# A change to a kernel

A Trainium2 kernel in raw Bass. Each change is traced through the code before it is run; then its result is given, and at the end why.

## The inputs

From the reference program:

~~~python
D_MODEL = 1024
BATCH = 1
SEQ = 256
DEPTH = 1
MLA_HEADS = 8
MLA_Q_RANK = 384
MLA_KV_RANK = 256
MLA_NOPE = 64
MLA_ROPE = 32
MLA_V = 64
MLA_SCALE = 1.0 / math.sqrt(MLA_NOPE + MLA_ROPE)
ROPE_THETA = 10000.0
FOX_HEADS = 8
FOX_DIM = 64
FOX_SCALE = 1.0 / math.sqrt(FOX_DIM)
D_FF = 2816
CONV_WIDTH = 3
BLOCK_Q = 128
EPS = 1e-6
N_ADA = 6
IN_SPLITS = (
    MLA_Q_RANK,
    MLA_KV_RANK,
    MLA_ROPE,
    FOX_HEADS * FOX_DIM,
    FOX_HEADS * FOX_DIM,
    FOX_HEADS * FOX_DIM,
    FOX_HEADS,
    D_MODEL,
    D_MODEL,
)
D_IN = sum(IN_SPLITS)
IN_OFFSETS = tuple(int(v) for v in np.cumsum(IN_SPLITS)[:-1])
D_MIX = D_MODEL
D_CONV = D_MIX // 2
D_ATTN = D_MIX - D_CONV
CONV_GROUPS = 8
HEAD_DIM = 64
V_DIM = 2 * HEAD_DIM
N_HEADS = D_ATTN // V_DIM
Q_WIDTH = N_HEADS * 2 * HEAD_DIM
D_IN_2 = 3 * D_CONV + 2 * Q_WIDTH + N_HEADS * V_DIM
Q_BLOCK = 128
N_EXPERT_GROUPS = 4
EXPERTS_PER_GROUP = 8
TOP_K = 2
D_EXPERT = D_MODEL // 2
_drawn_inputs = setup_inputs
def setup_inputs(seed=0):
    out = dict(first_inputs(seed))
    for name, value in second_inputs(seed + 1).items():
        if name != "x":
            out[name + "_2"] = value
    return out
def setup_inputs(seed=0):
    import zlib
    import numpy as np
    out = dict(_drawn_inputs(seed))
    spreads = {}
    factors = {'q_norm_g': 3.365,
     'kv_norm_g': 2.671,
     'conv_b': 3.641,
     'q_norm_g_2': 2.728,
     'k_norm_g_2': 3.502,
     'lambda_k2_2': 3.998,
     'conv_out_g_2': 11.115,
     'attn_subln_g_2': 12.358,
     'ffn_norm_g_2': 5.17}
    for name, (base, spread) in spreads.items():
        noise = np.random.default_rng([zlib.crc32(name.encode()), seed]).standard_normal(out[name].shape)
        drawn = base * np.exp(spread * noise) if base else spread * noise
        out[name] = __import__('jax').numpy.asarray(drawn.astype(out[name].dtype))
    for name, factor in factors.items():
        out[name] = (out[name] * factor).astype(out[name].dtype)
    return out
~~~

## The kernel

This version passes the check below. Parts that the changes do not touch are left out, as marked.

~~~python
import math
from contextlib import ExitStack
import numpy as np
import concourse.bass as bass
from concourse import mybir
F32 = mybir.dt.float32
F32R = mybir.dt.float32r
I32 = mybir.dt.int32
ALU = mybir.AluOpType
ACT = mybir.ActivationFunctionType
AX_X = mybir.AxisListType.X
P = 128
SEQ = 256
TT = SEQ // P
# ... lines 15 to 41 left out
FIRST_BANKS = (3, 1, 6, 7)
# ... lines 43 to 47 left out
Y_PASS = 4 * PAIRS + 2
# ... lines 49 to 153 left out
def two_pi_parts():
    parts, rest = [], 2 * math.pi
    for _ in range(3):
# ... lines 157 to 161 left out
def build(nc, t, out):
    ctx = ExitStack()
    sems = {}
    def S(name):
        if name not in sems:
            sems[name] = ctx.enter_context(nc.semaphore(name))
        return sems[name]
    def sb(name, shape, dt=F32):
        return ctx.enter_context(nc.sbuf_tensor(name, shape, dt))
    with ctx:
        ps = ctx.enter_context(nc.psum_tensor("ps", [P, 8, 512], F32))
# ... lines 173 to 212 left out
        ident = sb("ident", [P, P])
        tri_ones = sb("tri_ones", [P, 2 * P])
        tri, ones = tri_ones[:, 0:P], tri_ones[:, P:2 * P]
# ... lines 216 to 296 left out
        lsel, oh1, oh2, etmp, l2 = (rt(TT, EPG) for _ in range(5))
        m1, m2, wm, w1, w2 = (rt(TT) for _ in range(5))
# ... lines 299 to 316 left out
        hnH = aH[:, 0:8, :].rearrange("p a b -> p (a b)").rearrange("p (t d) -> p t d", t=TT)
        hnL = aL[:, 0:8, :].rearrange("p a b -> p (a b)").rearrange("p (t d) -> p t d", t=TT)
# ... lines 319 to 326 left out
        items, n_chunk, base_loaded, _ = dense_items()
# ... lines 328 to 362 left out
        def _(sp):
# ... lines 364 to 414 left out
            for i in range(6):
                tt, cs = i % 2, (slice(0, 512), slice(512, 768), slice(768, 1024))[i // 2]
                sp.wait_ge(S("y_sum"), n * Y_PASS + max(i - 1, 0))
# ... lines 418 to 420 left out
        def _(pool):
# ... lines 422 to 429 left out
            link(nc.gpsimd.memset(ident[:], 0.0))
            link(nc.gpsimd.affine_select(out=ident[:], in_=ident[:], compare_op=ALU.not_equal, fill=1.0, base=0,
# ... lines 432 to 475 left out
        def _(act):
# ... lines 477 to 788 left out
            for i in range(4):
# ... lines 790 to 792 left out
                nc.scalar.activation(hnH[:, tt, cs], ps[:, 4 + 2 * tt + hf, :], ACT.Copy).then_inc(S("hn_high"), 1)
                nc.scalar.activation(y_tok[tt][:, cs], ps[:, 4 + 2 * tt + hf, :], ACT.Copy).then_inc(S("y_sum"), 1)
            act.wait_ge(S("y_sum"), 4)
# ... lines 796 to 799 left out
            def gather_out(turn, i, bank):
                act.wait_ge(S("gathered"), turn * 4 + (i + 1))
                for kk in range(2):
                    g2 = ROW["ffn_g2"] + 2 * i + kk
                    ins = nc.scalar.activation(xg[:, 2 * i + kk, :], ps[:, bank, SEQ * kk:SEQ * kk + SEQ], ACT.Copy,
# ... lines 805 to 815 left out
            with act.Fori(0, n) as p:
                for i in range(4):
                    gather_out(p * TURNS, i, FIRST_BANKS[i])
# ... lines 819 to 861 left out
        def _(pe):
            def mm(o_, l, r, start, stop):
                return nc.tensor.matmul(o_, l, r, start=start, stop=stop, skip_group_check=True)
            def chunk(name, ci, xh, xl, by_token, banks=None, first=True, last=True, ready=None, between=None):
# ... lines 866 to 871 left out
                for kk in range(kn):
                    k = k0 + kk
                    if kk and between is not None:
# ... lines 875 to 877 left out
                    st, sp_ = first and k == 0, last and k == it["kn"] - 1
                    h = wh[:, c % CHUNKS, kk * n:(kk + 1) * n]
                    l = wl[:, c % CHUNKS, kk * n:(kk + 1) * n]
                    if by_token:
                        for tt in range(TT):
                            ts = slice(tt * P, tt * P + P)
                            o_ = ps[:, b0 + tt, 0:n]
                            mm(o_, xh[:, k, ts], h, st, False)
                            mm(o_, xl[:, k, ts], h, False, False)
                            ins = mm(o_, xh[:, k, ts], l, False, sp_)
                    else:
                        for m in range(n // P):
                            cs = slice(m * P, m * P + P)
                            o_ = ps[:, b0 + m // 2, 256 * (m % 2):256 * (m % 2) + 256]
                            mm(o_, h[:, cs], xh[:, k, :], st and m % 2 == 0, False)
                            mm(o_, h[:, cs], xl[:, k, :], False, False)
                            ins = mm(o_, l[:, cs], xh[:, k, :], False, sp_)
                ins.then_inc(S("chunk_used"), 1)
            def linear(name, xh, xl, by_token, banks=None, first=True, last=True, ready=None):
                for ci in range(len(IT[name]["chunks"])):
                    chunk(name, ci, xh, xl, by_token, banks, first, last, ready)
            def ada_part(third, i):
# ... lines 900 to 902 left out
                for kk in range(2):
                    k = 2 * i + kk
                    for q in range(4):
                        ins = mm(ps[32 * q:32 * q + 1, 7, :], cact[:, k:k + 1], w[:, kk, 512 * q:512 * q + 512],
                                 k == 0, k == KD - 1)
                ins.then_inc(S("ada_used"), 1)
            def ada_cols(name, c0):
# ... lines 910 to 912 left out
                for kk in range(it["kn"]):
                    k = it["srcs"][0][1] + kk
                    n = it["n"] // 4
                    for q in range(4):
                        ins = mm(ps[32 * q:32 * q + 1, 7, c0:c0 + n], cact[:, k:k + 1], w[:, kk, n * q:n * q + n],
                                 k == 0, k == KD - 1)
                ins.then_inc(S("ada_used"), 1)
            def turn_cols(i, c0, n):
                pe.wait_ge(S("ada_row"), i)
                for c in range(c0, c0 + n, P):
                    ins = nc.tensor.transpose(ps[:, 6, c:c + P], ada_row[:, c:c + P], ident[:])
                ins.then_inc(S("ada_turned"), 1)
            def ada_turn(n):
                pe.wait_ge(S("ada_row"), n)
                for s in range(4):
                    ins = nc.tensor.transpose(ps[:, 6, s * P:s * P + P], ada_row[:, s * P:s * P + P], ident[:])
                ins.then_inc(S("ada_turned"), 1)
            def norm_totals(n, bank, k0=0, k1=KD):
                rows_n = 2 if n == 2 else 1
                for k in range(k0, k1):
                    pe.wait_ge(S("norm_sq"), SQ_BASE[n] + k + 1)
                    for tt in range(TT):
                        ins = mm(ps[:, bank, rows_n * tt:rows_n * tt + rows_n], n_sq[:, k, tt * P:tt * P + P],
                                 gain_sq[:, k, :] if n == 2 else ones[:, 0:1], k == 0 and tt == 0, k == KD - 1)
                if k1 == KD:
                    ins.then_inc(S("norm_sum"), 1)
            def norm_spread(ready, count, src, bank, c0=0):
                pe.wait_ge(S(ready), count)
                for tt in range(TT):
                    ins = mm(ps[:, bank, c0 + tt * P:c0 + tt * P + P], src[:, tt:tt + 1].to_broadcast([P, P]), ident[:],
# ... lines 943 to 946 left out
            for k in range(KD):
                ins = mm(ps[:, 2 + k // 4, P * (k % 4):P * (k % 4) + P], cact[:, k:k + 1].to_broadcast([P, P]), ident[:],
# ... lines 949 to 955 left out
            def keep_warm(n):
                for _ in range(n):
                    mm(ps[:, IT["cq"]["acc"], 0:P], ones, ident[:], True, True)
# ... lines 959 to 979 left out
            for j in range(5):
                for tt in range(TT):
                    src = cqkv[:, tt, j * P:j * P + P]
                    ins = nc.tensor.transpose(ps[:, 4 + j // 2, 256 * (j % 2) + P * tt:256 * (j % 2) + P * tt + P], src, ident[:])
# ... lines 984 to 991 left out
            mm(ps[:, 6, 264:272], ones, logf[:, 0, :], False, False)
# ... lines 993 to 1009 left out
            for i in range(4):
                for src, bank, sem, free in ((q_tok, 4, "q_turned", "qT_out"), (k_tok, 6, "k_turned", "kT_out")):
                    if i >= 2:
                        pe.wait_ge(S(free), i - 1)
                    for hh in range(2):
                        for tt in range(TT):
                            c0 = 256 * hh + P * tt
                            ins = nc.tensor.transpose(ps[0:QK, bank + i % 2, c0:c0 + P], src[:, tt, 2 * i + hh, :], ident[:])
                    ins.then_inc(S(sem), 1)
            def fox_scores(a):
                if a >= 2:
                    pe.wait_ge(S("att_in"), a)
                for tt, (c0, n) in enumerate(((0, P), (P, 2 * P))):
# ... lines 1023 to 1025 left out
                    for i in range(2):
                        r = slice(64 * i, 64 * i + HEADS)
                        ins = mm(ps[:, 2 + i, c0:c0 + n], ident[r, 64 * i + a + i:64 * i + a + i + 1].to_broadcast([HEADS, P]),
# ... lines 1029 to 1040 left out
            def turn(a):
# ... lines 1042 to 1044 left out
                for i, c0 in enumerate((0, P, 2 * P)):
                    ins = nc.tensor.transpose(ps[:, 4, i * P:i * P + P], prob_of(a)[:, c0:c0 + P], ident[:])
# ... lines 1047 to 1098 left out
            for m in range(4):
                o_ = ps[:, it["acc"] + m // 2, 256 * (m % 2):256 * (m % 2) + 256]
                for kk in range(2):
                    h = wh[:, c % CHUNKS, kk * it["n"] + m * P:kk * it["n"] + m * P + P]
                    l = wl[:, c % CHUNKS, kk * it["n"] + m * P:kk * it["n"] + m * P + P]
                    mm(o_, h, hH[:, 6 + kk, :], False, False)
                    mm(o_, h, hL[:, 6 + kk, :], False, False)
                    ins = mm(o_, l, hH[:, 6 + kk, :], False, kk == 1)
# ... lines 1107 to 1129 left out
            for m in range(KD):
                o_ = ps[:, 4 + m // 2, 256 * (m % 2):256 * (m % 2) + 256]
                for kk in range(2):
                    h = wh[:, (it["c0"] + kk) % CHUNKS, m * P:m * P + P]
                    l = wl[:, (it["c0"] + kk) % CHUNKS, m * P:m * P + P]
                    mm(o_, h, aH[:, 8 + kk, :], False, False)
                    mm(o_, h, aL[:, 8 + kk, :], False, False)
                    ins = mm(o_, l, aH[:, 8 + kk, :], False, kk == 1)
# ... lines 1138 to 1157 left out
            def turn_in(src, bank, sem):
                for i in range(2):
                    for hh in range(2):
                        for tt in range(TT):
                            h = 2 * i + hh
                            ins = nc.tensor.transpose(ps[:, bank + i, 256 * hh + P * tt:256 * hh + P * tt + P],
                                                      src[:, tt, h * P:h * P + P], ident[:])
# ... lines 1165 to 1168 left out
            mm(ps[:, 0, 0:2], ones, lam[:, 0:2], True, True).then_inc(S("lam_steps"), 1)
# ... lines 1170 to 1186 left out
            def turn2(h):
# ... lines 1188 to 1190 left out
                for i, c0 in enumerate((0, P, 2 * P)):
                    ins = nc.tensor.transpose(ps[:, 4, i * P:i * P + P], prob_of(N1 + 2 * h)[:, c0:c0 + P], ident[:])
                ins.then_inc(S("diff_turned"), 1)
            def turn_o2(h):
# ... lines 1195 to 1197 left out
                for tt in range(TT):
                    ins = nc.tensor.transpose(ps[:, 5 - h % 2, P * tt:P * tt + P], o2[:, tt, h * P:h * P + P], ident[:])
# ... lines 1200 to 1223 left out
            pe.wait_ge(S("cg_out"), 2)
            chunk("bg", 0, hH, hL, False)
            values2(1)
            scores2(3)
            chunk("bg", 1, hH, hL, False)
            turn2(2)
            turn_o2(0)
            chunk("bg", 2, hH, hL, False)
            values2(2)
            turn2(3)
            chunk("bg", 3, hH, hL, False)
            values2(3)
            turn_o2(1)
            pe.wait_ge(S("att_in"), N1 + N2)
            it = IT["w2o_attn"]
            c = it["c0"]
            pe.wait_ge(S("chunk_low"), c + 1)
            pe.wait_ge(S("mix_low"), 1)
            for m in (4, 5, 6, 7, 0, 1, 2, 3):
                if m == 0:
                    pe.wait_ge(S("cy_ready"), 2)
                cs = slice(m * P, m * P + P)
                o_ = ps[:, m // 2, 256 * (m % 2):256 * (m % 2) + 256]
                mm(o_, wh[:, c % CHUNKS, cs], aH[:, 4, :], m % 2 == 0, False)
                mm(o_, wh[:, c % CHUNKS, cs], aL[:, 4, :], False, False)
                ins = mm(o_, wl[:, c % CHUNKS, cs], aH[:, 4, :], False, False)
            ins.then_inc(S("chunk_used"), 1)
            o_in = ("mix_low", [1, 2, 3, 4])
            turn_o2(2)
            chunk("w2o_attn", 1, aH[:, 4:8], aL[:, 4:8], False, 0, True, False, o_in)
            pe.wait_ge(S("cv_sq"), 1)
            pe.wait_ge(S("o2_out"), 3)
            for tt in range(TT):
                for m in range(4):
                    c0 = 8 * tt + 2 * m
                    ins = mm(ps[:, 6, c0:c0 + 2], csq[:, m, tt * P:tt * P + P], half_ind[:], tt == 0 and m == 0, True)
            ins.then_inc(S("cv_sum"), 1)
            turn_o2(3)
            chunk("w2o_attn", 2, aH[:, 4:8], aL[:, 4:8], False, 0, True, False, o_in)
            pe.wait_ge(S("cv_rstd"), 1)
            for m in range(4):
                for tt in range(TT):
                    for g in range(2):
                        c0 = 8 * tt + 2 * m + g
                        ins = mm(ps[64 * g:64 * g + 64, 6 + m // 2, 256 * (m % 2) + P * tt:256 * (m % 2) + P * tt + P],
                                 rstd[:, c0:c0 + 1].to_broadcast([P, 64]), ident[:], tt == 0 and m % 2 == 0, True)
            ins.then_inc(S("cv_bc"), 1)
            chunk("w2o_attn", 3, aH[:, 4:8], aL[:, 4:8], False, 0, True, False, o_in)
            for ci in range(3):
                chunk("w2o_conv", ci, aH, aL, False, 0, False, True, ("mix_low", [5, 6, 7, 8]))
            def router(k):
                pe.wait_ge(S("xT_ready"), XT_BASE[4] + max(k + 1, 2))
                for tt in range(TT):
                    ins = mm(lg[:, tt, :], xT[:, k, tt * P:tt * P + P], wr[:, k, :], k == 0 and tt == 0, k == KD - 1)
                return ins
            def turn_res(i):
                hf, tt = divmod(i, 2)
                for j in range(4):
                    ins = nc.tensor.transpose(ps[:, 4 + 2 * tt + hf, j * P:j * P + P],
                                              xT[:, 4 * hf + j, tt * P:tt * P + P], ident[:])
                ins.then_inc(S("res_turned"), 1)
            pe.wait_ge(S("router_scaled"), 1)
            pe.wait_ge(S("mixF"), 4)
            it = IT["w2o_conv"]
            c = it["c0"] + 3
            pe.wait_ge(S("chunk_low"), c + 1)
            pe.wait_ge(S("mix_low"), 8)
            for m in range(KD):
                cs = slice(m * P, m * P + P)
                o_ = ps[:, m // 2, 256 * (m % 2):256 * (m % 2) + 256]
                mm(o_, wh[:, c % CHUNKS, cs], aH[:, 3, :], False, False)
                mm(o_, wh[:, c % CHUNKS, cs], aL[:, 3, :], False, False)
                ins = mm(o_, wl[:, c % CHUNKS, cs], aH[:, 3, :], False, True)
                if m % 2:
                    ins.then_inc(S("chunk_used" if m == KD - 1 else "w2o_bank"), 1)
                if m in (3, 5):
                    router(m - 3)
                    router(m - 2)
            for k in range(4, KD):
                ins = router(k)
# ... lines 1304 to 1309 stand in the diff
            mm(ps[:, 2, 32:64], ones_r, s0, False, False)
# ... lines 1311 to 1325 stand in the diff
                    mm(ps[:, 5, 256:259], pick[:, tt, P * r:P * r + P], comb[:, tt, pair, :], tt == 0, tt == TT - 1)
                for tt in range(TT):
                    ins = nc.tensor.transpose(ps[:, 5, P * tt:P * tt + P], pick[:, tt, P * r:P * r + P], ident[:])
                ins.then_inc(S("pick_turned"), 1)
            def gate_or_up(p, part, q):
                for half in range(2):
                    u = GATE_AT[q] + 2 * part + half
                    pe.wait_ge(*unit_loaded(u, p))
                    w = unit(u)
                    for kk in range(4):
                        k = 4 * half + kk
                        if part == 0 and q % 2 == 0 and k % 2 == 0:
                            pe.wait_ge(S("xg_out"), p * (4 * TURNS) + (2 * q + k // 2 + 1))
                        for j in range(2):
                            c0 = 64 * (2 * (q % 2) + j)
                            ins = mm(ps[64 * j:64 * j + 64, part, :], xg[:, k, c0:c0 + 64],
                                     w[:, 2048 * j + 512 * kk:2048 * j + 512 * kk + 512], k == 0, k == KD - 1)
                    ins.then_inc(S("unit_used"), 1)
            def down(p, q, hf, bank):
                pe.wait_ge(*unit_loaded(DOWN_AT[q] + hf, p))
                w = unit(DOWN_AT[q] + hf)
                for k in range(4):
                    for j in range(2):
                        ins = mm(ps[64 * j:64 * j + 64, bank, :], eactT[:, k, 64 * j:64 * j + 64],
                                 w[:, 2048 * j + 512 * k:2048 * j + 512 * k + 512], k == 0, k == 3)
                ins.then_inc(S("unit_used"), 1)
            def put(q, tt, c0, n, bank):
                r = slice(P * tt, P * tt + P)
                mm(ps[:, bank, 0:n], pickT[:, q % 2, r], eH[:, c0:c0 + n], True, False)
                mm(ps[:, bank, 0:n], pickT[:, q % 2, r], eL[:, c0:c0 + n], False, True).then_inc(S("e_put"), 1)
            def puts(p, q):
                pe.wait_ge(S("pickT_out"), p * PAIRS + (q + 1))
                if q:
                    pe.wait_ge(S("y_sum"), p * Y_PASS + (4 * q + 4))
                for hf in range(2):
                    pe.wait_ge(S("e_low"), p * E_PASS + (2 * q + hf + 1))
                    for tt in range(TT):
                        put(q, tt, 512 * hf, 512, (3, 6, 4, 7)[2 * hf + tt])
            def turn_act(p, q):
                pe.wait_ge(S("e_act"), p * PAIRS + (q + 1))
                for f in range(4):
                    ins = nc.tensor.transpose(ps[:, 2, f * P:f * P + P], eact[:, f * P:f * P + P], ident[:])
                ins.then_inc(S("e_turned"), 1)
            pe.wait_ge(S("npass_ready"), 1)
# ... lines 1370 to 1379 stand in the diff
                    y_sum = p * Y_PASS + (4 * q - 4)
                    gathers = q % 2 and q < PAIRS - 1
                    def next_slots():
                        pe.wait_ge(S("pickT_out"), pair + 1)
                        slots_of(parity if q % 2 else (q // 2) % 2, 1 - q % 2, q + 1)
                    if q == 1:
                        pe.wait_ge(S("e_silu"), pair)
                    gate_or_up(p, 0, q)
                    if q == 0:
                        pe.wait_ge(S("sel"), 2)
                        slots_of(0, 0, 0)
                    elif q == 1:
                        turn_act(p, 0)
                        pe.wait_ge(S("pickT_out"), pair)
                        slots_of(0, 1, 1)
                    else:
                        puts(p, q - 2)
                    gate_or_up(p, 1, q)
                    if gathers:
                        pe.wait_ge(S("pick_half"), turn * 2 + 2)
                        for i in range(2):
                            if q > 1:
                                pe.wait_ge(S("y_sum"), y_sum + (2 * i + 2))
                            gather(parity, i, 6 + i)
                    if q:
                        pe.wait_ge(S("e_actT"), pair)
                        for hf in range(2):
                            if q > 1:
                                pe.wait_ge(S("y_sum"), y_sum + (2 * hf + 1))
                            down(p, q - 1, hf, 3 + hf)
                            if hf == 0 and q < PAIRS - 1:
                                next_slots()
                            if gathers:
                                pe.wait_ge(S("xg_out"), turn * 4 + (hf + 1))
                                gather(parity, 2 + hf, 6 + hf)
                        turn_act(p, q)
                puts(p, PAIRS - 2)
                pe.wait_ge(S("e_actT"), p * PAIRS + PAIRS)
                down(p, PAIRS - 1, 0, 0)
                for quarter in range(2):
                    if quarter == 0:
                        pe.wait_ge(*unit_loaded(PER_PASS - 1, p))
                    else:
                        pe.wait_ge(S("quarter_loaded"), p * 16 + 16)
                    w = unit(PER_PASS - 1)[:, 2048 * quarter:2048 * quarter + 2048]
                    for k in range(4):
                        for j in range(2):
                            ins = mm(ps[64 * j:64 * j + 64, 1 + quarter, 0:256], eactT[:, k, 64 * j:64 * j + 64],
                                     w[:, 1024 * j + 256 * k:1024 * j + 256 * k + 256], k == 0, k == 3)
                    ins.then_inc(S("unit_used" if quarter else "quarter_done"), 1)
                    if quarter == 0:
                        pe.wait_ge(S("e_low"), p * E_PASS + (2 * PAIRS - 1))
                        pe.wait_ge(S("pickT_out"), p * PAIRS + PAIRS)
                        pe.wait_ge(S("y_sum"), p * Y_PASS + (4 * PAIRS))
                        for tt in range(TT):
                            put(PAIRS - 1, tt, 0, 512, 3 + tt)
                for quarter in range(2):
                    pe.wait_ge(S("e_low"), p * E_PASS + (2 * PAIRS + quarter))
                    for tt in range(TT):
                        put(PAIRS - 1, tt, 512 + 256 * quarter, 256, (6, 7, 0, 5)[2 * quarter + tt])
                pe.wait_ge(S("y_sum"), p * Y_PASS + (Y_PASS + 4))
        @block.vector
        def _(dve):
            chain = [0]
            V = nc.vector
            def link(ins):
                chain[0] += 1
                ins.then_inc(S("dve_chain"), 1)
                dve.wait_ge(S("dve_chain"), chain[0])
            def split(name, a=0, b=None):
                it = IT[name]
                for ci in range(a, len(it["chunks"]) if b is None else b):
                    c = it["c0"] + ci
                    dve.wait_ge(S("chunk_high"), c + 1)
                    src, n = raw_chunk(it, ci)
                    V.tensor_tensor(wl[:, c % CHUNKS, 0:n], src, wh[:, c % CHUNKS, 0:n].bitcast(F32), ALU.subtract)\
                        .then_inc(S("chunk_low"), 1)
            def done(name):
                dve.wait_ge(S("chunk_used"), IT[name]["c1"])
            def mean_sq(dst, src, width, sem):
                V.tensor_scalar(dst, src, 1.0 / width, EPS, ALU.mult, ALU.add).then_inc(S(sem), 1)
            def norm_mean(n, count, bank):
                rows_n = 2 if n == 2 else 1
                dve.wait_ge(S("norm_sum"), count)
                cols = ps[:, bank, 0:rows_n * TT].rearrange("p (t r) -> p r t", t=TT)
# ... lines 1465 to 1929 left out
                                ps[:, IT["cg"]["acc"] + i, :].rearrange("p (a b) -> p a b", a=2),
                                cz[:, 2 * i:2 * i + 2, :], ALU.mult).then_inc(S("cg_out"), 1)
            logits_in(N1 + 4)
            logits_in(N1 + 5)
            mean_o2(0)
            split("bg", 2, 3)
            scale_o2(0)
            diffs(2)
            logits_in(N1 + 6)
            logits_in(N1 + 7)
            mean_o2(1)
            split("bg", 3)
            scale_o2(1)
            diffs(3)
            taps(1)
            low_o2(0)
            split("w2o_attn", 0, 1)
            taps(2)
            done("bg")
            for i in range(2):
                v = cy[:, 2 * i:2 * i + 2, :]
                V.tensor_tensor(v, v, ps[:, IT["bg"]["acc"] + i, :].rearrange("p (a b) -> p a b", a=2), ALU.mult)\
                    .then_inc(S("cy_ready"), 1)
            mean_o2(2)
            split("w2o_attn", 1, 2)
            low_o2(1)
            scale_o2(2)
            mean_o2(3)
            split("w2o_attn", 2, 3)
            low_o2(2)
            scale_o2(3)
            dve.wait_ge(S("cv_sum"), 1)
            mean_sq_of(ms, ps[:, 6, :], 8, D_CONV // 8, "cv_ms")
            split("w2o_attn", 3)
            low_o2(3)
            split("w2o_conv", 0, 2)
            dve.wait_ge(S("cv_bc"), 1)
            for m in range(4):
                V.scalar_tensor_tensor(out=cy[:, m, :], in0=cy[:, m, :],
                                       scalar=colT[:, ROW["conv_out_g2"] + m:ROW["conv_out_g2"] + m + 1],
                                       in1=ps[:, 6 + m // 2, 256 * (m % 2):256 * (m % 2) + 256],
                                       op0=ALU.mult, op1=ALU.mult).then_inc(S("mixF"), 1)
            for m in range(4):
                dve.wait_ge(S("mix_high"), N_HEADS2 + m + 1)
                V.tensor_tensor(aL[:, m, :], cy[:, m, :], aH[:, m, :].bitcast(F32), ALU.subtract).then_inc(S("mix_low"), 1)
            split("w2o_conv", 2)
            V.tensor_copy(eL[:, 640:640 + 2 * P], tri_ones[:]).then_inc(S("mixF"), 1)
            for m in range(KD):
                if m == KD - 2:
                    done("w2o_conv")
                elif m % 2 == 0:
                    dve.wait_ge(S("w2o_bank"), m // 2 + 1)
                V.tensor_tensor(xT[:, m, :], ps[:, m // 2, 256 * (m % 2):256 * (m % 2) + 256], xT[:, m, :], ALU.add)\
                    .then_inc(S("xT_ready"), 1)
            def low_tokens(i):
                hf, tt = divmod(i, 2)
                cs = slice(512 * hf, 512 * hf + 512)
                dve.wait_ge(S("hn_high"), i + 1)
                dve.wait_ge(S("y_sum"), i + 1)
                V.tensor_tensor(hnL[:, tt, cs], y_tok[tt][:, cs], hnH[:, tt, cs].bitcast(F32), ALU.subtract)\
                    .then_inc(S("hn_low"), 1)
            gl = lg[:, :, 0:GROUPS]
            def wide(v, n):
                return v.unsqueeze(2).to_broadcast([P, TT, n])
            dve.wait_ge(S("logits"), 1)
            link(V.tensor_reduce(gmax, gl, AX_X, ALU.max))
            link(V.tensor_tensor(gtmp, gl, wide(gmax, GROUPS), ALU.is_equal))
            link(V.tensor_tensor(gtmp, gtmp, desc[:, 0:GROUPS].unsqueeze(1).to_broadcast([P, TT, GROUPS]), ALU.mult))
            link(V.tensor_reduce(wm, gtmp, AX_X, ALU.max))
            link(V.tensor_tensor(goh, gtmp, wide(wm, GROUPS), ALU.is_equal))
            gw = goh.unsqueeze(3).to_broadcast([P, TT, GROUPS, EPG])
            link(V.tensor_tensor(gprod, lg[:, :, GROUPS:LG].rearrange("p t (g e) -> p t g e", g=GROUPS), gw, ALU.mult))
            link(V.tensor_reduce(lsel, gprod.rearrange("p t g e -> p t e g"), AX_X, ALU.add))
            link(V.tensor_tensor(beats, lsel.unsqueeze(2).to_broadcast([P, TT, EPG, EPG]),
                                 lsel.unsqueeze(3).to_broadcast([P, TT, EPG, EPG]), ALU.is_gt))
            link(V.tensor_tensor(beats, beats, later[:].unsqueeze(1).to_broadcast([P, TT, EPG, EPG]), ALU.mult))
            V.tensor_reduce(lost, beats, AX_X, ALU.add)
            link(V.tensor_reduce(kept, beats.rearrange("p t a b -> p t b a"), AX_X, ALU.add))
            link(V.scalar_tensor_tensor(out=lost, in0=lost, scalar=float(EPG - 2), in1=kept, op0=ALU.add, op1=ALU.subtract))
            desc_b = desc[:].unsqueeze(1).to_broadcast([P, TT, EPG])
# ... lines 2010 to 2017 stand in the diff
                                      sel[:, tt].rearrange("p g e -> p (g e)").bitcast(F32), ALU.mult)
            link(ins)
            link(V.tensor_reduce(npass_f[0:1, 0:1], ps[0:1, 2, 64:96], AX_X, ALU.max))
            link(V.tensor_scalar(npass[0:1, 1:2], npass_f[0:1, 0:1], float(CAP - 1), None, ALU.add))
            V.tensor_scalar(npass[0:1, 0:1], npass[0:1, 1:2], int(math.log2(CAP)), None, ALU.arith_shift_right)\
                .then_inc(S("npass_ready"), 1)
            def pick_tokens(e0, parity):
                for tt in range(TT):
                    V.tensor_tensor(pick_in[parity][:, tt, :].rearrange("p (e s) -> p e s", e=PER_IT),
                                    slot_no[:].unsqueeze(1).to_broadcast([P, PER_IT, CAP]),
# ... lines 2028 to 2034 stand in the diff
            V.scalar_tensor_tensor(out=oh1, in0=lost, scalar=2.0, in1=desc_b, op0=ALU.add, op1=ALU.is_equal)
            link(V.scalar_tensor_tensor(out=oh2, in0=lost, scalar=1.0, in1=desc_b, op0=ALU.add, op1=ALU.is_equal))
            V.tensor_reduce(m1, lsel, AX_X, ALU.max)
            link(V.tensor_tensor(l2, oh2, lsel, ALU.mult))
            link(V.tensor_reduce(m2, l2, AX_X, ALU.add))
            V.tensor_tensor(ed, m2, m1, ALU.subtract).then_inc(S("e_shift"), 1)
            dve.wait_ge(S("norm_rstd"), 5)
            for tt in range(TT):
                V.tensor_copy(comb[:, tt, :, 2], rstd[:, tt:tt + 1].to_broadcast([P, PAIRS]))
            dve.wait_ge(S("g_exp"), 1)
            link(V.tensor_reduce(gsum, gexp, AX_X, ALU.add))
            link(V.reciprocal(ggate, gsum))
            link(V.tensor_tensor(ggate, ggate, rstd[:, 0:TT], ALU.mult))
            dve.wait_ge(S("e_exp"), 1)
            link(V.tensor_scalar(w1, ed_e, 1.0, None, ALU.add))
            link(V.reciprocal(w1, w1))
            link(V.tensor_tensor(w2, ed_e, w1, ALU.mult))
            V.tensor_tensor(oh1, oh1, wide(w1, EPG), ALU.mult)
            link(V.tensor_tensor(oh2, oh2, wide(w2, EPG), ALU.mult))
            link(V.tensor_tensor(oh1, oh1, oh2, ALU.add))
            link(V.tensor_tensor(oh1, oh1, wide(ggate, EPG), ALU.mult))
            for tt in range(TT):
                ins = V.tensor_tensor(comb[:, tt].rearrange("p (g a) c -> p g a c", g=GROUPS)[:, :, :, 0:2],
                                      oh1[:, tt].rearrange("p (a c) -> p a c", c=2).unsqueeze(1)
                                      .to_broadcast([P, GROUPS, EPG // 2, 2]),
                                      goh[:, tt].unsqueeze(2).unsqueeze(3).to_broadcast([P, GROUPS, EPG // 2, 2]), ALU.mult)
            ins.then_inc(S("sel"), 1)
            dve.wait_ge(S("y_sum"), 4)
            dve.wait_ge(S("npass_ready"), 1)
            n = dve.value_load(npass[0:1, 0:1], min_val=1, max_val=SEQ // CAP)
            with dve.Fori(0, n) as p:
                def add_put(at, tt, c0, n, bank):
                    v = y_tok[tt][:, c0:c0 + n]
                    dve.wait_ge(S("e_put"), p * Y_PASS + (at + 1))
                    dve.wait_ge(S("y_sum"), p * Y_PASS + (at + 1))
                    V.tensor_tensor(v, v, ps[:, bank, 0:n], ALU.add).then_inc(S("y_sum"), 1)
                def low_out(at, c0, n, bank):
                    dve.wait_ge(S("e_high"), p * E_PASS + (at + 1))
                    cs = slice(c0, c0 + n)
                    V.tensor_tensor(eL[:, cs], ps[:, bank, 0:n], eH[:, cs].bitcast(F32), ALU.subtract).then_inc(S("e_low"), 1)
                def add_puts(q):
                    for i in range(4):
                        hf, tt = divmod(i, 2)
                        add_put(4 * q + i, tt, 512 * hf, 512, (3, 6, 4, 7)[i])
                for q in range(PAIRS):
                    pair = p * PAIRS + q
                    if q >= 2:
                        add_puts(q - 2)
                    dve.wait_ge(S("w_out"), pair + 1)
                    dve.wait_ge(S("e_silu"), pair + 1)
                    dve.wait_ge(S("unit_used"), p * PER_PASS + (GATE_AT[q] + 4))
                    V.scalar_tensor_tensor(out=eact, in0=sg, scalar=w_slot[:, 0:1], in1=ps[:, 1, :], op0=ALU.mult, op1=ALU.mult)\
                        .then_inc(S("e_act"), 1)
                    if q % 2 == 0 and q < PAIRS - 2:
                        turn = q // 2 + 1
                        dve.wait_ge(S("pick_turned"), pair + 1)
                        pick_tokens(turn * PER_IT, turn % 2)
                    if q:
                        low_out(2 * q - 2, 0, 512, 3)
                        low_out(2 * q - 1, 512, 512, 4)
                add_puts(PAIRS - 2)
                low_out(2 * PAIRS - 2, 0, 512, 0)
                low_out(2 * PAIRS - 1, 512, 256, 1)
                for tt in range(TT):
                    add_put(4 * PAIRS - 4 + tt, tt, 0, 512, 3 + tt)
                low_out(2 * PAIRS, 768, 256, 2)
                for i in range(4):
                    quarter, tt = divmod(i, 2)
                    add_put(4 * PAIRS - 2 + i, tt, 512 + 256 * quarter, 256, (6, 7, 0, 5)[i])
                V.tensor_scalar(slot_no[:], slot_no[:], float(CAP), None, ALU.add).then_inc(S("slot_next"), 1)
                dve.wait_ge(S("slot_next"), p + 1)
                pick_tokens(0, 0)
def kernel(**inputs):
    import concourse.bacc as bacc
    from concourse.bass_utils import run_bass_kernel_spmd
    nc = bacc.Bacc("TRN2", target_bir_lowering=False, num_devices=1, dynamic_dma_scratch_size=1024)
    given = {k: np.asarray(v) for k, v in inputs.items()}
    def flat(name):
        if name == "w_ada_T":
            return given["w_ada"].reshape(given["w_ada"].shape[-2:]).T
# ... lines 2115 to 2128 left out
    items, _, _, total = dense_items()
# ... lines 2130 to 2153 left out
~~~

## The check

Each version is built for the chip and then run in the instruction-level simulator with its race detector on. The run must end, and the outputs must be finite and agree with the reference within bounds. A version can fail by a data race, a semaphore race, a deadlock, NaN or inf, wrong values, a read of memory that it has not written, or a refusal by the build. The simulator fills memory that was never written with NaN and refuses most reads of bytes that still belong to an earlier tile. The race detector takes semaphore waits and drains, with what follows from them, as order. Queue order serves between TensorE's matmuls and transposes, except in the row-tile case below; on another engine it does not order a compute instruction's write after an earlier compute instruction's read, whatever the distance. It also counts as data races, when nothing orders them, two engines on one PSUM bank and 32-partition quadrant, reads included; two matmuls from different row tiles of one tiling mode into one bank and quadrant; and two Pool instructions in which different Q7 cores both read or both write the same 16 partitions, the cores being counted from each operand's start partition. A wait on an engine's compute instruction covers its earlier compute instructions. Most reads of SBUF or PSUM bytes last written under another tensor's name are refused, padding included.

## Change 1, to the kernel above

~~~diff
--- before.py
+++ after.py
@@ -1304,6 +1304,10 @@
             ins.then_inc(S("logits"), 1)
             for i in range(4):
                 turn_res(i)
+            def stay_awake(n):
+                for _ in range(n):
+                    mm(ps[:, 3, 0:P], ones, ident[:], True, True)
+            stay_awake(6)
             pe.wait_ge(S("sel"), 1)
             s0, s1 = (sel[:, tt].rearrange("p g e -> p (g e)") for tt in range(TT))
             mm(ps[:, 2, 0:32], tri_r, s0, True, True)
@@ -1311,15 +1315,18 @@
             mm(ps[:, 2, 32:64], tri_r, s1, False, True)
             mm(ps[0:1, 2, 64:96], ones_r[:, 0:1], s0, False, False)
             mm(ps[0:1, 2, 64:96], ones_r[:, 0:1], s1, False, True).then_inc(S("places"), 1)
-            def gather(parity, i, bank):
+            stay_awake(7)
+            def gather_part(parity, i, bank, tokens, first):
                 pick = pick_in[parity]
                 for kk in range(2):
                     k = 2 * i + kk
-                    o_ = ps[:, bank, 256 * kk:256 * kk + 256]
                     for tt in range(TT):
-                        mm(o_, hnH[:, tt, k * P:k * P + P], pick[:, tt, :], kk == 0 and tt == 0, False)
-                        ins = mm(o_, hnL[:, tt, k * P:k * P + P], pick[:, tt, :], False, tt == TT - 1)
-                ins.then_inc(S("gathered"), 1)
+                        ins = mm(ps[:, bank, 256 * kk:256 * kk + 256], tokens[:, tt, k * P:k * P + P], pick[:, tt, :],
+                                 first and kk == 0 and tt == 0, not first and tt == TT - 1)
+                return ins
+            def gather(parity, i, bank):
+                gather_part(parity, i, bank, hnH, True)
+                gather_part(parity, i, bank, hnL, False).then_inc(S("gathered"), 1)
             def slots_of(parity, r, pair):
                 pick = pick_in[parity].bitcast(F32)
                 for tt in range(TT):
@@ -1370,10 +1377,14 @@
             n = pe.value_load(npass[0:1, 0:1], min_val=1, max_val=SEQ // CAP)
             with pe.Fori(0, n) as p:
                 pe.wait_ge(S("pick_half"), p * (2 * TURNS) + 2)
-                for i in range(4):
-                    if i % 2 == 0:
-                        pe.wait_ge(S("hn_low"), i + 2)
-                    gather(0, i, FIRST_BANKS[i])
+                for two in (range(0, 2), range(2, 4)):
+                    pe.wait_ge(S("hn_high"), two[1] + 1)
+                    pe.wait_ge(S("y_sum"), two[1] + 1)
+                    for i in two:
+                        gather_part(0, i, FIRST_BANKS[i], hnH, True)
+                    pe.wait_ge(S("hn_low"), two[1] + 1)
+                    for i in two:
+                        gather_part(0, i, FIRST_BANKS[i], hnL, False).then_inc(S("gathered"), 1)
                 for q in range(PAIRS):
                     pair = p * PAIRS + q
                     turn, parity = p * TURNS + (q // 2 + 1), (q // 2 + 1) % 2
@@ -2010,8 +2021,7 @@
             link(V.tensor_tensor(etmp, lost, desc_b, ALU.is_lt))
             V.tensor_tensor(sel, etmp.unsqueeze(2).to_broadcast([P, TT, GROUPS, EPG]), gw, ALU.mult).then_inc(S("sel"), 1)
             V.tensor_tensor(gtmp, gl, wide(gmax, GROUPS), ALU.subtract).then_inc(S("g_shift"), 1)
-            for i in range(2):
-                low_tokens(i)
+            low_tokens(0)
             dve.wait_ge(S("places"), 1)
             for tt in range(TT):
                 ins = V.tensor_tensor(posm[:, tt, 0:EXPERTS], ps[:, 2, 32 * tt:32 * tt + 32],
@@ -2028,7 +2038,7 @@
                                     posm[:, tt, e0:e0 + PER_IT].unsqueeze(2).to_broadcast([P, PER_IT, CAP]), ALU.is_equal)\
                         .then_inc(S("pick_half"), 1)
             pick_tokens(0, 0)
-            for i in range(2, 4):
+            for i in range(1, 4):
                 low_tokens(i)
             dve.wait_ge(S("row_sq"), 2)
             mean_sq(ms[:, 0:TT], ssq[:, 0:TT], D, "norm_ms")
~~~

### Trace

1. The diff, hunk by hunk.
   - PE prelude: adds `stay_awake`, writing `ps[:, 3, 0:P]` from `ones` and `ident`, 6 times after `turn_res` and before the `sel` wait.
   - PE prelude: 7 more `stay_awake` trips after `places`. `gather` is split into `gather_part`, covering the high tokens, then the low ones.
   - PE loop head: the gathers go in pairs `(0,1)` and `(2,3)`. There are new waits on `hn_high` and `y_sum`, and the `hn_low` wait moves behind the high half. Banks are `FIRST_BANKS = (3, 1, 6, 7)`.
   - DVE: `low_tokens(0)` alone stays ahead of the `places` wait.
   - DVE: `low_tokens(1..3)` follow `pick_tokens(0, 0)`.

2. Does the first `stay_awake` meet a live reader of bank 3? The last `w2o_conv` chunk writes `ps[:, m // 2, ...]`, so m = 6, 7 land in bank 3. DVE reads them in the `xT` adds, each incrementing `xT_ready`. PE runs `router(k)` up to k = 7, with `pe.wait_ge(S("xT_ready"), XT_BASE[4] + max(k + 1, 2))`, that is base + 8. That is the eighth add, so both bank 3 reads have completed before `turn_res` and before the first dummy. No printed ACT line reads bank 3 in this stretch. Closed by the `router(7)` wait.

3. Could `lg` lie in bank 3, so that `start=True` or a concurrent DVE read matters? The `lg` declaration is left out. `router(0)` runs after m = 3 with `start=True`, while banks 2 and 3 still hold open `w2o_conv` sums that m = 4..7 extend with `start=False`. The Trainium skill's PSUM page states that a first matmul clears the written bits of the whole 2 KiB bank. An `lg` in bank 2 or 3 would therefore destroy sums that the passing version needs. Banks 4 to 7 are excluded because `turn_res` overwrites them with transposes before DVE has necessarily read the logits. The wait for two `xT_ready` counts frees exactly bank 0, which is where `lg` fits. Bank 3 is not it.

4. Are the operands of the dummies legal and written? `ones` and `ident` are F32 SBUF tensors; `keep_warm` issues the same matmul form, and `mm(ps[:, 0, 0:2], ones, lam...)` has used `ones` already. The later overwriting of `eL` concerns `tri_r`/`ones_r` copies, not `tri_ones`, whose last printed use is the DVE read into `eL`. The output is 128 fp32 columns in one bank. Both operands have 128 partitions, so there is no row-tile question.

5. Do the second seven dummies disturb `places`? Those sums lie in bank 2, the dummies in bank 3. DVE reads bank 2 for `posm` meanwhile, in a different bank. The next user of bank 3 is gather 0 on the PE queue itself, with `start=True`; TensorE writes land in issue order. No fault here.

6. Accumulation in the split gather. For i = 0, bank 3, high half: kk=0 tt=0 has start true, clears the bank and overwrites columns 0:256; tt=1 adds. kk=1 tt=0 has start false, finds columns 256:512 clear and overwrites; tt=1 adds. Then i = 1 does the same in bank 1. The low half for i = 0 has `first` False: four matmuls with start false, all adding. `stop` is true at tt=1 of each kk. Two distinct banks are open at most, so no group clears another. The later `gather(parity, i, 6 + i)` calls make both halves back to back, giving the same eight products. Values are unchanged but for summation order.

7. Loop-head waits by hand. `range(0, 2)[1]` is 1: waits 2, 2, 2. `range(2, 4)[1]` is 3: waits 4, 4, 4. Gather i reads columns 256i to 256i+255 for both tt. With `hf, tt = divmod(i, 2)`, columns 0:512 are ready at `hn_high` 2 and columns 512:1024 at 4. The ACT line deriving `tt` and `cs` is left out; `low_tokens` and `turn_res` both use `divmod(i, 2)` and pair with it. So `hnH` is covered before the high half, and `hnL` by `hn_low` 2 and 4 before the low half.

8. Are the ACT reads of banks 6 and 7 over before gathers 2 and 3 write there? ACT reads bank `4 + 2 * tt + hf`: bank 6 at i = 1, bank 7 at i = 3, the second read of each incrementing `y_sum`. The wait for `y_sum` 4 precedes gather 2, covering both. Without it `hn_high` alone would leave the second copy open. Banks 3 and 1 had their last readers covered by step 2.

9. Is the new `y_sum` wait a semaphore race? ACT makes the first four increments. DVE increments only after `dve.wait_ge(S("y_sum"), 4)`. Thus counts 2 and 4 can only be met by ACT. In pass p ≥ 1 all these thresholds are already exceeded, and the pass-end wait for `p * Y_PASS + (Y_PASS + 4)` has drained the bank readers.

10. `pick_half`: pass 0 waits 2, the two increments of `pick_tokens(0, 0)`, placed before `low_tokens(1)`. Does moving `low_tokens(1)` block anything? It waits on `hn_high` 2 and `y_sum` 2, from ACT, fed by `res_turned`, which PE issues before `sel`. PE reaches `hn_low` 2 after the high half, needing nothing that DVE makes after `low_tokens(3)`. `e_shift` still follows `low_tokens(3)`; ACT supplied `hn_high` 4 ahead of it in the earlier order as well. No cycle appears.

11. What did the moved `low_tokens(1)` order? The `posm` multiply reads `sel`; its order comes from `places`, which PE raises after waiting on `sel`. That path remains. The DVE write of `y_tok` in `add_put` after the `low_tokens` reads needs more than queue order: it waits on `e_put`, which PE issues after its `hn_low` 4 wait. Also intact. `hnL` over `aL` follows `res_turned` through `hn_high`, so after the `w2o_conv` reads.

12. `gathered` still rises once per i in order 0..3, after the low half, so `gather_out` at `turn * 4 + (i + 1)` reads complete banks. While ACT reads bank 3 after the first count, PE works in bank 1, then 6 and 7.

13. Weighing. No step ended in a fault. The riskiest new access is the early high-half write to banks 6 and 7, closed by `pe.wait_ge(S("y_sum"), two[1] + 1)`; next is the dummy in bank 3, closed by the `router(7)` wait. The residue is unseen ACT lines. The forecast is a pass.

Verdict before the run: it passes the check (chance of passing: 90 in 100).

### Result

The version passed the check.

## Why change 1 passed

A near version failed with a data race:

~~~text
PsumBankConflict: PSUM bank conflict (core 0): PE WRITE(ps) and the earlier Activation READ(ps) both use PSUM bank 7, partitions 0-31, and nothing orders them: the earlier instruction is Activation instruction #449 and engine PE is only synchronized with Activation instructions through #448.
Prior Instruction I-1721 : ACT Activation out=[dt.float32@y_tok1_set+512:[[1024, 128], [1, 512]]] in=[dt.float32@ps_set+3584:[[4096, 128], [1, 512]], 0, 1, 0] func=ActivationFunctionType.Copy  update:S[y_sum]++1
[cut]
~~~

From that version to this one:

~~~diff
--- before.py
+++ after.py
@@ -1380,4 +1380,5 @@
                 for two in (range(0, 2), range(2, 4)):
                     pe.wait_ge(S("hn_high"), two[1] + 1)
+                    pe.wait_ge(S("y_sum"), two[1] + 1)
                     for i in two:
                         gather_part(0, i, FIRST_BANKS[i], hnH, True)
~~~

The weakest point is the early high half of gathers 2 and 3. `FIRST_BANKS = (3, 1, 6, 7)` sends them to banks 6 and 7. ACT reads bank `4 + 2 * tt + hf` twice per token block, first into `hnH` with `hn_high`, then into `y_tok` with `y_sum`. In the kernel before the change, PE waited on `hn_low`, and `low_tokens` itself waits on both `hn_high` and `y_sum`, so both reads were covered. The split issues the high half before `hn_low`, and for bank 7 `hn_high` 4 alone covers only the first read. Bank 6's two reads come earlier in ACT's order, so `hn_high` 4 covers both.

The line `pe.wait_ge(S("y_sum"), two[1] + 1)` restores the second: its value is 4 before gathers 2 and 3, and only ACT's four copies can supply that, since DVE first adds after its own wait for 4.

The near version lacked that one line. Its message names ACT #449, reading `ps_set+3584` (7 × 512, bank 7) into `y_tok1_set+512` with `y_sum`, while PE was synchronized only through #448, likely the paired `hnH` copy. The message states the rule: two engines on one PSUM bank and partitions 0-31 need an order. The PSUM skill page also calls such a pair a collision, reads included.

The dummies in bank 3 are held by the `router(7)` wait, which covers the eighth `xT` add.

On a chip. No chip run of this version is shown, and a pass in the simulator leaves that open.

The trace in hindsight. The forecast was right. Step 8 decided it: bank 6 at i = 1, bank 7 at i = 3, and `y_sum` 4 covering the second copy. Its remark that `hn_high` alone would leave the second copy open is what the near run shows for bank 7; it holds for that bank alone, since the fourth `hn_high` comes after bank 6's second copy. Step 3 inferred the place of `lg` from its uses, since the declaration is left out, and steps 7 and 8 took `tt` on the ACT side from the pairing with `low_tokens`; the near message supports `tt` = 1 and the upper half for bank 7. The pass settles, for the simulator, the open doubts about unseen ACT lines and the dummies in bank 3.

To carry over. When a consumer is moved ahead of a wait that covered several earlier readers of its PSUM bank, list each reader of that bank and check that the replacement waits reach the last one, not only the one that produces the operand.
